# A change to a kernel

A Trainium2 kernel in Tile. Each change is traced through the code before it is run; then its result is given, and at the end why.

## The inputs

From the reference program:

~~~python
D_MODEL = 1024
BATCH = 1
SEQ = 256
DEPTH = 1
CONV_CH = 512
CONV_WIDTH = 31
N_HEADS = 8
N_KV_HEADS = 2
HEAD_DIM = 64
WINDOW = 128
ATTN_BLOCK = 128
N_GROUPS = 4
EXPERTS_PER_GROUP = 8
N_EXPERTS = N_GROUPS * EXPERTS_PER_GROUP
EXPERT_TOP_K = 2
D_FF_EXPERT = 512
MOE_BLOCK = 128
NORM_EPS = 1e-6
Q_DIM = N_HEADS * HEAD_DIM
KV_DIM = N_KV_HEADS * HEAD_DIM
IN_COLS = 2 * CONV_CH + Q_DIM + 2 * KV_DIM + 2 * D_MODEL
GRID_W = 64
CTX_LEN = 256
EPS = 1e-6
AXIS_ROPE_DIM = HEAD_DIM // 2
ROPE_THETA = 10000.0
Q_BLOCK = 128
HY_DIM = D_MODEL // 2
HY_ORDER = 2
HY_SHORT = 3
HY_EMB_BANDS = 16
HY_EMB_DIM = 1 + 2 * HY_EMB_BANDS
HY_FFN = 64
HY_FAST_DECAY = 0.3
HY_SLOW_DECAY = 1.5
HY_TARGET = 1e-2
Q_DIM_2 = N_HEADS * HEAD_DIM
KV_DIM_2 = N_KV_HEADS * HEAD_DIM
HY_COLS = (HY_ORDER + 1) * HY_DIM
GATE_COLS = 2 * D_MODEL
IN_COLS_2 = Q_DIM_2 + 2 * KV_DIM_2 + HY_COLS + GATE_COLS
PEER_HEADS = 8
PEER_N_KEYS = 128
PEER_N_EXPERTS = PEER_N_KEYS * PEER_N_KEYS
PEER_DK = 256
def setup_inputs(seed=0):
    out = dict(first_inputs(seed))
    for name, value in second_inputs(seed + 1).items():
        if name != "x":
            out[name + "_2"] = value
    return out
def setup_inputs(seed=0):
    import zlib
    import numpy as np
    out = dict(_drawn_inputs(seed))
    spreads = {}
    factors = {'g_mix': 2.696,
     'ln_conv_b': 3.033,
     'sinks': 3.08,
     'b_group': 4.952,
     'b_expert': 3.096,
     'norm_mix_g_2': 5.067,
     'norm_ffn_g_2': 23.96,
     'q_norm_g_2': 23.706,
     'k_norm_g_2': 27.862,
     'hy_conv_b_2': 4.854,
     'hf_b1_2': 5.451,
     'hf_b2_2': 5.047,
     'hf_b3_2': 3.728,
     'hf_freq_2': 8.0,
     'final_norm_g_2': 7.849,
     'b_dw': 3.029,
     'ln_conv_g': 4.182}
    for name, (base, spread) in spreads.items():
        noise = np.random.default_rng([zlib.crc32(name.encode()), seed]).standard_normal(out[name].shape)
        drawn = base * np.exp(spread * noise) if base else spread * noise
        out[name] = __import__('jax').numpy.asarray(drawn.astype(out[name].dtype))
    for name, factor in factors.items():
        out[name] = (out[name] * factor).astype(out[name].dtype)
    return out
~~~

## The kernel

This version passes the check below. Parts that the changes do not touch are left out, as marked.

~~~python
import math
from contextlib import ExitStack
import numpy as np
import concourse.bass as bass
import concourse.tile as tile
from concourse import mybir
F32 = mybir.dt.float32
F32R = mybir.dt.float32r
BF = mybir.dt.bfloat16
I32 = mybir.dt.int32
U32 = mybir.dt.uint32
AF = mybir.ActivationFunctionType
# ... lines 13 to 16 left out
D = 1024
S = 256
# ... lines 19 to 22 left out
    o = 0
    for name, n in (("g_mix", 8), ("b_dw", 4), ("w_dw", 124), ("ln_g", 4), ("ln_b", 4),
                    ("g_ffn", 8), ("norm_mix", 8), ("norm_ffn", 8), ("hcw", 36), ("hcb", 12),
                    ("ada_b", 48), ("hfb", 4), ("cc", 16), ("gfin", 8)):
        _CV[name] = (o, n)
        o += n
    return o
NCV = _cv_layout()
_RV = {"sinks": (0, 8), "rb": (8, 36), "qg": (44, 64), "kg": (108, 64)}
NRV = 172
class K:
    NF = 2
    HQ = (0, 2, 3, 3)
    FA = (3, 5, 7)
    F4 = (1, 4, 7, 10, 13)
    def __init__(self, tc, A, out, dbg=None):
        self.tc, self.nc, self.A, self.out, self.dbg = tc, tc.nc, A, out, dbg or {}
        self.n = 0
    def T(self, pool, shape, dt=F32, tag=None, bufs=None):
        self.n += 1
        nm = f"{tag or 't'}_{self.n}"
        kw = {"bufs": bufs} if bufs else {}
        return pool.tile(list(shape), dt, name=nm, tag=tag or nm, **kw)
# ... lines 46 to 51 stand in the diff
        if p is None:
            v = tag[:, :math.prod(shape)]
            if len(shape) == 2:
                v = v.rearrange("p (a b) -> p a b", a=shape[0])
            (eng or self.nc.sync).dma_start(v, src)
            return v
        if self.wrap and self.wi == len(pools):
            self.wpools, self.wrap, self.wi = self.wrap, None, 0
        t = self.T(p, [128, 1024], F32, tag)
        n = 1
        for s in shape:
            n *= s
        v = t[:, :n]
        if len(shape) == 2:
            v = v.rearrange("p (a b) -> p a b", a=shape[0])
        (eng or self.nc.sync).dma_start(v, src)
        return v
    def wsplit(self, w, o=None):
        shp = list(w.shape)
        if o:
            hi, lo = o
        else:
            hi = self.T(self.hp, shp, F32R, "hi")
            lo = self.T(self.hp, shp, F32R, "lo")
        ins = self.nc.scalar.activation(hi, w, AF.Copy)
        self.last_split = self.nc.vector.tensor_tensor(lo, w, hi.bitcast(F32), op=OP.subtract)
        if self.holds:
            h = self.holds.pop(0)
# ... lines 80 to 82 left out
        return hi, lo
# ... lines 84 to 94 left out
    def split(self, pool, src, tag, bufs=None):
        shp = list(src.shape)
        hi = self.T(pool, shp, F32R, tag + "h", bufs)
        lo = self.T(pool, shp, F32R, tag + "l", bufs)
        self.nc.scalar.activation(hi, src, AF.Copy)
        self.nc.vector.tensor_tensor(lo, src, hi.bitcast(F32), op=OP.subtract)
        return hi, lo
    def mm3(self, ps, ah, al, bh, bl, first, last):
        mm = self.nc.tensor.matmul
        ins = mm(ps, ah, bh, start=first, stop=False)
# ... lines 105 to 131 left out
            nc.vector.scalar_tensor_tensor(scr, x, 1.0, x, op0=OP.mult, op1=OP.mult, accum_out=ss)
        else:
            self.last_sq = nc.scalar.activation(scr, x, AF.Square, accum_out=ss)
        if c == 0:
            nc.vector.tensor_scalar(e, ss, 1.0 / D, EPS, op0=OP.mult, op1=OP.add)
        else:
            nc.vector.tensor_scalar(v, ss, 1.0 / D, e, op0=OP.mult, op1=OP.add)
            nc.gpsimd.tensor_tensor(y, v, self.mhalf[:, 0:1], op=OP.pow)
        return self.rq[4]
    def cv(self, name, i=0, n=1):
        o, w = _CV[name]
        return self.cvt[:, o + i:o + i + n]
    def build(self):
        tc, nc, A = self.tc, self.nc, self.A
        with ExitStack() as es:
            keep = es.enter_context(tc.tile_pool(name="keep", bufs=1))
            self.keep = keep
            self.wA = es.enter_context(tc.tile_pool(name="wA", bufs=4))
            self.hp = es.enter_context(tc.tile_pool(name="hp", bufs=3))
            self.pp = es.enter_context(tc.tile_pool(name="pp", bufs=8, space=PSUM))
            self.dp = es.enter_context(tc.tile_pool(name="dp", bufs=1, space=DRAM))
            er = es.enter_context(ExitStack())
# ... lines 154 to 160 stand in the diff
                self.l1 = l1 = pool(e1, "l1")
                self.l2 = pool(e1, "l2")
                ew = ExitStack()
                wB = pool(ew, "wB", 7)
                self.wpools = [(self.wA, "wA")] * 4 + [(wB, "wB")] * 7
                self.h = self.T(l1, [128, 2, D], F32, "h")
                for t in range(2):
                    nc.sync.dma_start(self.h[:, t, :], A["x"][t * 128:(t + 1) * 128, :])
                self.cvt = self.T(l1, [128, NCV], F32, "cv")
                nc.sync.dma_start(self.cvt, A["cvec"])
                self.ident = self.T(keep, [128, 128], F32, "ident")
                nc.scalar.dma_start(self.ident, A["ident"])
                self.mhalf = self.T(keep, [128, 32], F32, "mhalf")
                nc.vector.memset(self.mhalf, -0.5)
                nc.scalar.activation(self.T(keep, [128, 1], F32, "warm"), self.mhalf[:, 0:1], AF.Tanh)
                self.iota = self.T(keep, [128, 128], F32, "iota")
                nc.scalar.dma_start(self.iota, A["iota"].to_broadcast([128, 128]))
                self.rev4 = self.T(keep, [128, 4], F32, "rev4")
                nc.vector.tensor_scalar(self.rev4, self.iota[:, 0:4], -1.0, 4.0, op0=OP.mult, op1=OP.add)
                tri = self.T(l1, [128, 128], F32, "tri")
                nc.scalar.dma_start(tri, A["tri"])
                self.trib, self.oneb = self.T(l1, [128, 128], BF, "trib"), self.T(l1, [128, 128], BF, "oneb")
                self.tri = tri
                self.rv = self.T(l1, [128, NRV], F32, "rv")
                nc.scalar.dma_start(self.rv, A["rvec"].to_broadcast([128, NRV]))
                with ExitStack() as e2:
                    self.m1 = pool(e2, "m1")
                    self.adag = self.ada()
                    self.mix1()
                    self.ada_late()
                with ExitStack() as e2:
                    self.me = pool(e2, "me")
                    self.wE = ExitStack()
                    wC = pool(e2, "wC", 3)
                    self.early = [(self.l2, n) for n in ("kv", "kfc", "kfa0", "kfb0", "kfa1", "kfb1")]
# ... lines 196 to 203 stand in the diff
                    self.m2o = pool(e2, "m2o")
                    self.m2e = ExitStack()
                    self.wpools = [(self.wA, "wA")] * 4 + [(pool(self.m2e, "wD", 3), "wD")] * 3
                    self.m2 = pool(self.m2e, "m2")
                    self.mix2()
                    self.peer_in()
            with ExitStack() as e1:
                self.pb = pool(e1, "pb")
                self.rt = pool(e1, "rt")
                self.gp = pool(e1, "gp", 3)
                self.peer()
    def xT(self, pool, x3, rstd, sc, bi, tag, xr=None, f=None, both=False, x32=None, early=(0,), behind=None):
        nc = self.nc
        fpool = f or pool
        xr = x3 if xr is x3 else self.T(xr or pool, [128, 2, D], F32, "xxr")
        for t in range(2):
            iv = nc.vector.tensor_scalar(xr[:, t, :], x3[:, t, :], rstd[:, t:t + 1], None, op0=OP.mult)
            if behind:
                self.after(iv, behind)
        ia = self.last_sq
        if both:
            hl = self.T(pool, [128, 8, 2, S], F32R, tag)
            hi, lo = hl[:, :, 0], hl[:, :, 1]
        else:
            hi = self.T(pool, [128, 8, S], F32R, tag + "h")
            lo = self.T(pool, [128, 8, S], F32R, tag + "l")
        pv = [self.ps().rearrange("p (a t) -> p a t", a=2) for _ in range(4)]
# ... lines 231 to 237 left out
        holds = [(ia, iv) if e else None for e in early]
        pairs = []
        for k in range(8):
            a, p = k % 2, pv[k % 4][:, k // 4, :]
            if bi:
                if a == 0:
                    f = self.T(fpool, [128, 2, S], F32, "xf", 2)
                i0, ia = ia, nc.scalar.activation(hi[:, k, :], p, AF.Identity, scale=sc(k), bias=bi(k))
# ... lines 246 to 252 left out
                if a:
                    iv = nc.vector.tensor_tensor(lo[:, k - 1:k + 1, :], f, hi[:, k - 1:k + 1, :].bitcast(F32),
                                                 op=OP.subtract)
            else:
                ia = nc.scalar.activation(hi[:, k, :], p, AF.Copy, scale=sc(k))
                iv = nc.vector.scalar_tensor_tensor(lo[:, k, :], p, sc(k), hi[:, k, :].bitcast(F32),
# ... lines 259 to 261 left out
        self.holds = holds + [pairs[q] for q in self.HQ]
# ... lines 263 to 266 left out
        return hl if both else (hi, lo)
    def col_group(self, srcs, xh, xl):
        w = [self.wsplit(self.wload(src, [8, 128])) for src in srcs]
        p = [self.ps()[:, :S] for _ in srcs]
# ... lines 271 to 297 left out
    def ada_late(self):
        for b in self.late:
            self.ada_part(*b)
        self.late = []
    def ada(self):
        nc, A, keep, l1 = self.nc, self.A, self.keep, self.l1
        cst = self.T(l1, [128, 8, 32], F32, "cst")
        nc.vector.memset(cst, 0.0)
        cc = self.cv("cc", 0, 16)
        th = self.T(l1, [128, 16], F32, "cth")
        nc.scalar.activation(th, cc, AF.Tanh, scale=0.5)
        nc.vector.scalar_tensor_tensor(th, th, 1.0, cc, op0=OP.add, op1=OP.mult)
        for i in range(2):
            nc.vector.tensor_scalar(cst[:, :, i], th[:, 8 * i:8 * i + 8], 0.5, None, op0=OP.mult)
        self.modT = self.T(keep, [128, 48, 2], F32, "modT")
        for b in range(4):
            w = []
            for u in range(4):
                w.append(self.wload(A["ada"][4 * b + u].rearrange("p (k c) -> p k c", k=2), [2, 512]))
                if u == 1:
                    p = self.ps()
                if u % 2:
                    for k in range(2 * u - 2, 2 * u + 2):
                        g = k % 4
                        ins = nc.tensor.matmul(p[32 * g:32 * g + 32, :], cst[:, k, :], w[k // 2][:, k % 2, :],
                                               start=k < 4, stop=k >= 4)
                        if b > 1:
                            self.after(ins, self.routed)
                if u == 1 and b < 2:
# ... lines 327 to 333 stand in the diff
    def ada_part(self, b, sx):
        nc = self.nc
        q = self.ps()
        for a in range(4):
            ins = nc.tensor.transpose(q[:, a * 128:(a + 1) * 128], sx[:, a * 128:(a + 1) * 128], self.ident)
            if b > 1:
                self.after(ins, self.gathered_pe)
        for i in range(2):
            nc.vector.tensor_reduce(
                self.modT[:, 4 * b:4 * b + 4, i],
                q.rearrange("p (a g r) -> p a g r", a=4, g=4)[:, :, :, i], axis=AX.X, op=OP.add)
    def ada_end(self):
        self.ada_late()
        self.ma = self.T(self.keep, [128, 3, 8], F32, "ma")
        self.ada_vec(0, 16, 2, ((8, 0, "norm_mix"), (8, 1, "norm_mix")), 0)
        self.nc.vector.tensor_tensor(self.ma[:, 0, :], self.ma[:, 0, :], self.cv("gfin", 0, 8), op=OP.mult)
    def ada_vec(self, lo, hi, n, parts=(), i0=0):
        nc, m = self.nc, self.modT
        nc.vector.tensor_tensor(m[:, lo:hi, 0:n], m[:, lo:hi, 0:n],
                                self.cv("ada_b", lo, hi - lo)[:, :, None].to_broadcast([128, hi - lo, n]), op=OP.add)
        for i, (o, c, nm) in enumerate(parts):
            nc.vector.scalar_tensor_tensor(self.ma[:, i0 + i, :], m[:, o:o + 8, c], 1.0, self.cv(nm, 0, 8),
                                           op0=OP.add, op1=OP.mult)
    def ada_row(self):
# ... lines 358 to 360 left out
        th = self.T(self.hp, [128, D], F32, "lo")
# ... lines 362 to 383 left out
    def mix1(self):
        nc, m1, A = self.nc, self.m1, self.A
        ws = A["ws1"]
        wi = [0]
        def nxt():
            wi[0] += 1
            return ws[wi[0] - 1]
        self.ada_on, self.ada_n, self.ada_to, self.late = False, 0, 8, []
        for c, t in ((0, 0), (1, 0), (0, 1), (1, 1)):
            rstd = self.rms_part(m1, self.h, t, c, "r1", c == 1)
        x32 = self.T(m1, [128, 8, S], F32, "x32")
        xh, xl = self.xT(m1, self.h, rstd, lambda k: self.cv("g_mix", k), None, "x", x32=x32, early=(1,))
        nc.gpsimd.tensor_copy(self.trib, self.tri)
        nc.gpsimd.memset(self.oneb, 1.0)
        vt = self.T(m1, [128, 4, 30 + S], F32, "vt")
        nc.vector.memset(vt[:, :, 0:30], 0.0)
        acc = self.T(m1, [128, 4, S], F32, "acc")
        b2 = self.T(m1, [128, 4], F32, "b2")
# ... lines 402 to 418 left out
        def pace():
            for _ in range(6):
# ... lines 421 to 423 left out
        for i in range(4):
            if i == 1:
                self.pace = pace
            pa = self.col_tile(nxt().rearrange("p (k c) -> p k c", k=8), xh, xl)
            pg = self.col_tile(nxt().rearrange("p (k c) -> p k c", k=8), xh, xl)
            th = self.T(m1, [128, S], F32, "th", 2)
# ... lines 430 to 432 left out
        qT = self.T(m1, [128, 4, S], F32, "qT")
        for j in range(4):
            p = self.col_tile(nxt().rearrange("p (k c) -> p k c", k=8), xh, xl)
            nc.scalar.activation(qT[:, j, :], p, AF.Copy)
        kT = self.T(m1, [128, S], F32, "kT")
        p = self.col_tile(nxt().rearrange("p (k c) -> p k c", k=8), xh, xl)
        nc.scalar.activation(kT, p, AF.Copy)
        v = self.T(m1, [128, 2, 128], F32, "v")
        w = self.wload(nxt().rearrange("p (k c) -> p k c", k=8), [8, 128])
# ... lines 442 to 450 left out
        th = self.T(m1, [128, 16, S], F32, "thg")
        for j in range(16):
            src = nxt().rearrange("p (k c) -> p k c", k=8)
# ... lines 454 to 457 left out
        for g in (cg, self.ag):
            for _ in g:
# ... lines 460 to 462 left out
        mh = self.T(m1, [128, 8, S], F32R, "xh")
        ml = self.T(m1, [128, 8, S], F32R, "xl")
        for jj in range(4):
            for _ in range(2):
                self.ada_step()
            wa = self.wsplit(self.wload(nxt(), [1024]))
# ... lines 469 to 472 left out
        for _ in lg:
            pass
        for jj in range(4):
            wc = self.wsplit(self.wload(nxt(), [1024]))
            self.ada_step()
            for a in range(2):
                j = 2 * jj + a
                self.merge_b(j, wc, a, convh, convl, th[:, j, :], th[:, 8 + j, :], mh, ml, m1)
# ... lines 481 to 484 left out
        def more():
            x = self.T(m1, [128, 2, 2, 512], F32R, "x32")
            return x[:, 0], x[:, 1]
        self.tokmajor_out(nxt, mh, ml, fin, more)
# ... lines 489 to 506 left out
    def tokmajor_out(self, nxt, mh, ml, fin, more):
        def part(w, kk, t, p):
            wh, wl = w
            s = slice(t * 128, (t + 1) * 128)
            for a in range(2):
                k = 2 * kk + a
                self.mm3(p[t], mh[:, k, s], ml[:, k, s], wh[:, a, :], wl[:, a, :], k == 0, k == 7)
        for c in range(2):
            p = [self.ps(), self.ps()]
            ws = []
            for kk in range(4):
                ws.append(self.wsplit(self.wload(nxt().rearrange("p (k c) -> p k c", k=2), [2, 512]),
                                      more() if kk == 3 else None))
                if kk < 2:
                    for t in range(2):
                        part(ws[kk], kk, t, p)
            for t in range(2):
                for kk in (2, 3):
                    part(ws[kk], kk, t, p)
                fin(t, c, p[t])
    def conv_ln(self, acc):
        nc, m1 = self.nc, self.m1
        chl = self.T(m1, [128, 2, 4, S], F32R, "pT")
        ch, cl = chl[:, 0], chl[:, 1]
        yield ch, cl
        ones = self.T(m1, [128, 128], F32, "ones")
# ... lines 533 to 536 left out
        mu = self.T(m1, [128, S], F32, "mu")
# ... lines 538 to 540 left out
        sq = self.T(m1, [128, 4, S], F32, "xxr")
# ... lines 542 to 549 left out
        rs = self.rsqrt(m1, pv, 0.25 / 512, [128, 2])
        dg = self.T(m1, [128, 2, 128], F32, "dg")
# ... lines 552 to 559 left out
        hb = self.T(m1, [128, 8], F32, "hb")
        nc.vector.tensor_scalar(hb[:, 0:4], self.cv("ln_g", 0, 4), 0.5, None, op0=OP.mult)
        nc.vector.tensor_scalar(hb[:, 4:8], self.cv("ln_b", 0, 4), 0.5, None, op0=OP.mult)
        for i in range(4):
            th = self.T(m1, [128, S], F32, "th", 2)
            z = self.T(m1, [128, S], F32, "z", 3)
# ... lines 566 to 571 left out
    def attn1(self, qT, kT, v):
        nc, m1, A = self.nc, self.m1, self.A
        bias = self.T(m1, [128, 8, S], F32, "alibi")
        nc.scalar.dma_start(bias, A["alibi"])
        oh = self.T(m1, [128, 4, S], F32R, "oh")
        ol = self.T(m1, [128, 4, S], F32R, "ol")
        yield oh, ol
        for n in range(2):
# ... lines 580 to 582 left out
            sc = self.T(m1, [128, 8, S], F32, "xxr")
            for jj in range(2):
                pp = [self.ps().rearrange("p (a k) -> p a k", a=2) for _ in range(2)]
# ... lines 586 to 596 left out
            mx = self.T(m1, [128, 8], F32, "mx", 2)
# ... lines 598 to 600 left out
            nm = self.T(m1, [128, 8], F32, "nm", 2)
            nc.vector.tensor_scalar(nm, mx, -1.0, None, op0=OP.mult)
            ds = self.T(m1, [128, 8], F32, "ds", 2)
            nc.vector.tensor_tensor(ds, sk, mx, op=OP.subtract)
            se = self.T(m1, [128, 8], F32, "se", 2)
            nc.scalar.activation(se, ds, AF.Exp)
            sm = self.T(m1, [128, 8], F32, "sm", 2)
# ... lines 608 to 614 left out
            r = self.T(m1, [128, 8], F32, "rc", 2)
# ... lines 616 to 623 left out
            pT = self.T(m1, [128, 2, 8, 128], F32, "pT")
# ... lines 625 to 643 left out
    def moe(self, wC):
        nc, me, A = self.nc, self.me, self.A
# ... lines 646 to 648 left out
        xT = self.T(me, [128, 8, S], F32, "XT", 2)
        pl = [self.ps(), self.ps()]
        pv = [self.ps().rearrange("p (a t) -> p a t", a=2) for _ in range(4)]
# ... lines 652 to 662 left out
        L = self.T(me, [128, 2, 36], F32, "L")
# ... lines 664 to 668 left out
        xh = self.T(me, [128, 2, D], F32R, "xnh")
        xl = self.T(me, [128, 2, D], F32R, "xnl")
# ... lines 671 to 675 left out
        def v(shape, dt=F32):
            return self.T(me, [128] + shape, dt)
        self.ada_on, self.ada_to = True, 16
        for _ in range(8):
# ... lines 680 to 713 left out
        R = v([2, 32])
# ... lines 715 to 717 left out
        def weights():
            if not weighted:
                weighted.append(1)
                first = nc.vector.tensor_copy(cnt, pr[:, 64:96])
                self.after(first, self.last_sel)
                nc.scalar.activation(ge, gd, AF.Exp)
                self.after(nc.vector.tensor_reduce(gs, ge, axis=AX.X, op=OP.add), first)
                nc.vector.reciprocal(pg, gs)
                w2, w1 = v([2, 2]), v([2])
                self.after(tt(w1, tv[:, :, 1], tv[:, :, 0], op=OP.subtract), first)
                nc.scalar.activation(w1, w1, AF.Exp)
                ts(gs, w1, 1.0, None, op0=OP.add)
                nc.vector.reciprocal(gs, gs)
                tt(w2[:, :, 0], gs, pg, op=OP.mult)
                tt(w2[:, :, 1], w2[:, :, 0], w1, op=OP.mult)
                tt(W, M, w2[:, :, 0:1].to_broadcast([128, 2, 32]), op=OP.mult)
                tt(M2, M2, w2[:, :, 1:2].to_broadcast([128, 2, 32]), op=OP.mult)
                tt(W, W, M2, op=OP.add)
                nc.vector.tensor_reduce(cmax, cnt, axis=AX.X, op=OP.max)
                nc.vector.tensor_copy(cmi, cmax)
            return W
        def low():
            prev = self.last_sel
            while parts:
                lk, hk, r, xk = parts.pop(0)
                ins = stt(lk, hk, r, xk, op0=OP.mult, op1=OP.subtract)
                self.after(ins, prev)
                prev = self.last_sel = ins
        self.R, self.W, self.cnt, self.cmi, self.xnh, self.xnl = R, W, cnt, cmi, xh, xl
        wg = A["w_gate"].rearrange("e (p k) f -> e p k f", p=128)
        wu = A["w_up"].rearrange("e (p k) f -> e p k f", p=128)
# ... lines 749 to 766 stand in the diff
                if e < hi:
                    back(e)
                    mid = self.expert_mid(st)
                    if pend:
                        self.combine(*pend)
                        pend = None
                    if e % 2 == 0:
                        sws.append(self.selw(cur[1], e % 4))
                    if e % 4 == 2 and e + 2 < 32:
                        nxt = group(e + 2)
                    back(e, True)
                if e > lo and e % 2 == 0:
# ... lines 779 to 790 stand in the diff
            if self.wrap or bg and steps * 2 >= (e + 1 - e0) * 3 or again and fresh:
                return
            if not bg:
                e0 = e
                self.open_bp()
                bg = self.background()
            fresh = next(bg, True)
            steps += 1
        first = self.gather(R[:, :, 0:4], lambda: weights()[:, :, 0:4], low=low)
        self.ada_end()
        r = self.wi % len(self.wpools)
        pools = self.wpools[r:] + self.wpools[:r] + wC
# ... lines 803 to 829 stand in the diff
                stt(x, cnt, lim, x, op0=OP.is_gt, op1=OP.add)
            nc.vector.tensor_copy(c0, x)
            for sh in (1, 2, 4, 8, 16):
                nc.vector.tensor_copy(c1[:, :sh], c0[:, :sh])
                tt(c1[:, sh:], c0[:, sh:], c0[:, :32 - sh], op=OP.add)
                c0, c1 = c1, c0
            tt(ex, c0, x, op=OP.subtract)
            for j in range(7):
                ts(oh, c0, float(j), None, op0=OP.is_gt)
                stt(oh, ex, float(j), oh, op0=OP.is_le, op1=OP.mult)
                s8 = ov[:, 7 + j, 0:8]
                tt(pr, oh, iota[:, 0:32], op=OP.mult)
                nc.vector.tensor_reduce(s8[:, 0:1], pr, axis=AX.X, op=OP.add)
                ts(bk, ex, -64.0, 64.0 * (j + 1), op0=OP.mult, op1=OP.add)
                tt(bk, bk, oh, op=OP.mult)
                nc.vector.tensor_reduce(s8[:, 1:2], bk, axis=AX.X, op=OP.add)
                nc.vector.tensor_reduce(s8[:, 2:3], oh, axis=AX.X, op=OP.add)
                ts(s8[:, 2:3], s8[:, 2:3], 1000.0, -1000.0, op0=OP.mult, op1=OP.add)
                tt(s8[:, 2:3], s8[:, 2:3], s8[:, 1:2], op=OP.subtract)
                rj, wj = [ov[:, 7 + j, 8 + 2 * i:10 + 2 * i][:, :, None] for i in range(2)]
                for t in range(2):
                    tt(pr, oh, self.R[:, t, :], op=OP.mult)
                    nc.vector.tensor_reduce(rj[:, t, :], pr, axis=AX.X, op=OP.add)
                    tt(pr, oh, self.W[:, t, :], op=OP.mult)
                    nc.vector.tensor_reduce(wj[:, t, :], pr, axis=AX.X, op=OP.add)
                ts(rj, rj, s8[:, 2:3], None, op0=OP.add)
                ei = ov[:, 7 + j, 16:17].bitcast(I32)
                nc.vector.tensor_copy(ei, s8[:, 0:1])
                e = nc.values_load(ei[0:1, 0:1], engines=[mybir.EngineType.SP], min_val=0, max_val=31)
                t = self.T(self.hp, [128, D], F32, "lo")
                XT, sw = self.gather(rj, lambda: wj, [self.T(self.hp, [128, 128], F32R, "lo"), t[:, 0:128], t[:, 512:D]])
                def part(w, a, n):
                    return w[bass.ds(e, 1), :, a:a + n, :].rearrange("a p k f -> p (a k) f")
# ... lines 863 to 869 stand in the diff
        tt = nc.vector.tensor_tensor
        n = R4.shape[2]
        sh = [128, 2, n, 64]
        if own:
            sg, sw = [x.rearrange("p (t e s) -> p t e s", t=2, e=n) for x in own[:2]]
            XT = own[2].rearrange("p (k s) -> p k s", k=8)
        else:
            sg = self.T(me, [128, 2, 4, 64], F32R, "selg", 2)[:, :, 0:n, :]
            sw = self.T(me, [128, 2, 4, 64], F32, "selw", 2)[:, :, 0:n, :]
            XT = self.T(me, [128, 8, 256], F32, "XT", 2)[:, :, 0:64 * n]
        self.last_sel = tt(sg, self.iota[:, None, None, 1:65].to_broadcast(sh), R4[:, :, :, None].to_broadcast(sh), op=OP.is_equal)
        if low:
            low()
        W4 = W4()
        tt(sw, sg.bitcast(F32), W4[:, :, :, None].to_broadcast(sh), op=OP.mult)
        pk = []
        def part(k, t, x, first, last):
            r = sg[:, t].rearrange("p e s -> p (e s)")
            self.gathered_pe = nc.tensor.matmul(pk[k // 2][:, k % 2, :], x[:, t, k * 128:(k + 1) * 128], r,
                                                start=first, stop=last)
        def out(k):
            self.last_act = nc.scalar.activation(XT[:, k, :], pk[k // 2][:, k % 2, :], AF.Copy, scale=self.cv("g_ffn", k))
        def bank():
            pk.append(self.ps().rearrange("p (a s) -> p a s", a=2)[:, :, 0:64 * n])
        if low:
            prev = None
            for t, x in ((0, self.xnh), (1, self.xnh), (0, self.xnl), (1, self.xnl)):
                for k in range(8):
                    if len(pk) <= k // 2:
                        bank()
                    last = x is self.xnl and t == 1
                    part(k, t, x, prev is None or x is self.xnh and t == 0 and k % 2 == 0,
                         last and k % 2 == 1)
                    if prev:
                        self.after(self.gathered_pe, prev)
                    prev = self.gathered_pe
                    if last and k % 2:
                        out(k - 1)
                        out(k)
        else:
            for k2 in range(4):
                bank()
                for k in (2 * k2, 2 * k2 + 1):
                    for t in range(2):
                        part(k, t, self.xnh, t == 0, False)
                        part(k, t, self.xnl, False, t == 1)
                for k in (2 * k2, 2 * k2 + 1):
                    out(k)
        return XT, sw
    def selw(self, sw, i, n=2):
        nc, me = self.nc, self.me
        s2 = self.T(me, [128, 2, 2, 64], F32, "sel2", 2)
        for a in range(2):
            nc.vector.tensor_copy(s2[:, :, a, :], sw[:, :, i + (1 - a if n == 2 else 0), :])
        p = self.ps().rearrange("p (o t) -> p o t", o=2)
        for o in range(2):
            for t in range(2):
                src = sw[:, t, i:i + 2, :] if o == 0 and n == 2 else s2[:, t]
                nc.tensor.transpose(p[:, o, t * 128:(t + 1) * 128], src.rearrange("p a s -> p (a s)"), self.ident)
        o = self.T(me, [128, 2, S], F32R, "selwT", 2)
        nc.vector.tensor_scalar(o, p, 0.0, None, op0=OP.not_equal)
        w = self.T(me, [128, 2], F32, "slotw", 3)
        nc.vector.tensor_reduce(w, p, axis=AX.X, op=OP.add)
# ... lines 933 to 943 stand in the diff
                    nc.tensor.matmul(p[64 * s:64 * s + 64, :], XT[:, k, :], w[s][:, a, :],
                                     start=k == 0, stop=k == 7)
        ex = self.T(me, [128, 512], F32, "ex", 2)
        nc.scalar.activation(ex, p, AF.Copy)
        return ex
    def expert_mid(self, ex):
        nc, me = self.nc, self.me
        p = self.ps().rearrange("p (j s) -> p j s", j=4)
        for j in range(4):
            nc.tensor.transpose(p[:, j, :], ex[:, j::4], self.ident)
        th = self.T(me, [128, 4, 64], F32, "eth")
        nc.scalar.activation(th, p[:, :, 0:64], AF.Tanh, scale=0.5)
        nc.vector.scalar_tensor_tensor(th, th, 1.0, p[:, :, 0:64], op0=OP.add, op1=OP.mult)
        m = self.T(me, [128, 4, 64], F32, "em", 2)
        nc.vector.scalar_tensor_tensor(m, th, 0.5, p[:, :, 64:128], op0=OP.mult, op1=OP.mult)
        return m
    def expert_down(self, m, d, odd, sw, y=None):
        nc, me = self.nc, self.me
        p = self.ps()
        for j in range(4):
            w = self.wload(d(j), [1024])
            for s in (odd, 1 - odd):
                r = 64 * (s ^ odd)
                nc.tensor.matmul(p[r:r + 64, :], m[:, j, :], w[:, 512 * s:512 * s + 512], start=j == 0, stop=j == 3)
        if y is None:
            y = [self.T(me, [128, 2, 512], F32R, "ey" + n) for n in "hl"]
        for s in range(2):
            r = slice(64 * (s ^ odd), 64 * (s ^ odd) + 64)
            w = sw[1][r, s:s + 1]
            nc.scalar.activation(y[0][r, s, :], p[r, :], AF.Copy, scale=w)
            nc.vector.scalar_tensor_tensor(y[1][r, s, :], p[r, :], w, y[0][r, s, :].bitcast(F32),
                                           op0=OP.mult, op1=OP.subtract)
        return y
    def combine(self, y, sw, n=2):
        nc = self.nc
        for t in range(2):
            for s in range(2):
                r = slice(0, 128) if n == 2 else slice(64 * s, 64 * s + 64)
                p = self.ps()
                for i in range(2):
                    nc.tensor.matmul(p, sw[0][r, s, t * 128:(t + 1) * 128], y[i][r, s, :], start=i == 0, stop=i == 1)
                hh = self.h[:, t, s * 512:(s + 1) * 512]
                nc.vector.tensor_tensor(hh, hh, p, op=OP.add)
    def background(self):
        nc, A, l1, hp = self.nc, self.A, self.l2, self.hp
        bp = self.bp
# ... lines 990 to 992 left out
        cx, ss = [], self.T(bp, [128, 2], F32, "css")
        for t in range(2):
            c = self.T(hp, [128, D], F32, "hi")
            nc.scalar.dma_start(c, A["ctx"][t * 128:(t + 1) * 128, :])
            sq = self.T(hp, [128, D], F32, "lo")
# ... lines 998 to 1001 left out
        rs = self.rsqrt(bp, ss, 1.0 / D, [128, 2])
# ... lines 1003 to 1006 left out
        for k2 in range(4):
            if k2 % 2 == 0:
                hc.append(self.T(hp, [128, 4, S], F32, "lo"))
# ... lines 1010 to 1019 left out
        kc = self.T(bp, [128, 2, 128], F32, "sa", 1)
        for i in range(2):
            w = self.T(hp, [128, 8, 128], F32, "hi")
# ... lines 1023 to 1031 left out
        sq = self.T(bp, [128, 2, 128], F32, "sn", 1)
        nc.scalar.activation(sq, kc, AF.Square)
        s4 = self.T(bp, [128, 4], F32, "kcs")
        nc.vector.tensor_reduce(s4, sq.rearrange("p t (h d) -> p (t h) d", h=2), axis=AX.X, op=OP.add)
        r4 = self.rsqrt(bp, s4, 1.0 / 64, [128, 4], tag="rs4")
# ... lines 1037 to 1046 left out
        zT = self.T(bp, [33, S], F32, "zT")
        nc.scalar.dma_start(zT, A["zT"])
        wf = self.T(bp, [64, 192], F32, "wf")
        nc.scalar.dma_start(wf, A["hfw"])
        hb = self.cv("hfb", 0, 4)[0:64]
        cur, w = zT, wf[0:33, 0:64]
        for i in range(3):
            p = self.ps()[0:64, :S]
            nc.tensor.matmul(p, w, cur, start=True, stop=True)
            a = self.T(bp, [64, S], F32, "sa", 1)
            n = self.T(bp, [64, S], F32, "sn", 1)
# ... lines 1058 to 1063 left out
            cur = self.T(bp, [64, S], F32, "sh", 2)
            nc.scalar.activation(cur, a, AF.Sin)
            if i < 2:
                w = wf[:, 64 * (i + 1):64 * (i + 2)]
            yield True
        dec = self.T(bp, [128, 2, 512], F32, "dec")
        nc.scalar.dma_start(dec, A["decay"])
        FK = self.T(bp, [128, 2, 640], F32, "FK")
        nc.scalar.dma_start(FK, A["dftk"])
        ones = self.T(bp, [128, 128], F32, "ones")
# ... lines 1074 to 1076 left out
        for o in range(2):
            rsk = self.T(hp, [128, 2, 512], F32, "lo")
            rn, sk = rsk[:, 0], rsk[:, 1]
            nc.scalar.dma_start(sk, A["skip"][o:o + 1, :].to_broadcast([128, 512]))
            ab = self.T(bp, [128, 512], F32, "ab", 1)
            fb = []
            w4 = self.T(hp, [64, 2, 512], F32, "hi")
            nc.scalar.dma_start(w4, A["hfw4"][:, 1024 * o:1024 * o + 1024].rearrange("p (a c) -> p a c", a=2))
            for dr in range(2):
                f = self.T(hp, [128, 2, 512], F32, "hi")
                for t in range(2):
                    p = self.ps()
                    nc.tensor.matmul(p, cur[:, t * 128:(t + 1) * 128], w4[:, dr, :], start=True, stop=True)
# ... lines 1090 to 1094 left out
                    else:
                        aa = self.T(bp, [128, 512], F32, "aa", 1)
# ... lines 1097 to 1104 left out
            sm = self.T(hp, [128, 2, 512], F32, "lo")
            df = self.T(hp, [128, 2, 512], F32, "lo")
# ... lines 1107 to 1121 left out
    def mix2(self):
# ... lines 1123 to 1125 left out
        wi = [0]
        def nxt():
            wi[0] += 1
            return ws[wi[0] - 1]
# ... lines 1130 to 1134 left out
        for t in range(2):
            o = slice(t, t + 1)
            scr = self.T(self.hp, [128, D], F32, "lo")
# ... lines 1138 to 1146 left out
            last = nc.gpsimd.tensor_tensor(rs[:, o], v[:, o], self.mhalf[:, o], op=OP.pow)
# ... lines 1148 to 1159 left out
        for u in range(4):
            wh, wl = self.wsplit(self.wload(nxt().rearrange("p (k c) -> p k c", k=2), [2, 512]))
# ... lines 1162 to 1169 left out
        for u in range(2):
            wh, wl = self.wsplit(self.wload(nxt().rearrange("p (k c) -> p k c", k=4), [4, 256]))
# ... lines 1172 to 1200 left out
        late = []
        for i in range(12):
            p = self.col_tile(nxt().rearrange("p (k c) -> p k c", k=8), xh, xl)
            if len(late) > 1 or late and i > 7:
                turn(*late.pop(0))
# ... lines 1206 to 1210 left out
            if i < 8:
                late.append((i, z))
# ... lines 1213 to 1217 left out
        for j in range(16):
# ... lines 1219 to 1222 left out
            p = self.col_tile(nxt().rearrange("p (k c) -> p k c", k=8), xh, xl)
            nc.scalar.activation(th[:, j, :], p, AF.Tanh, scale=0.5)
        self.pace = None
        for _ in ag:
# ... lines 1227 to 1229 left out
        for jj in range(4):
            wa = self.wsplit(self.wload(nxt(), [1024]))
# ... lines 1232 to 1235 left out
        for _ in hg:
            pass
        hh, hl = self.hy
        for jj in range(4):
            wh = self.wsplit(self.wload(nxt(), [1024]))
# ... lines 1241 to 1246 left out
        self.m2e.close()
        self.wpools = [(self.wA, "wA")]
# ... lines 1249 to 1259 left out
        self.tokmajor_out(nxt, mh, ml, fin, more)
    def attn2(self, qk, rope):
# ... lines 1262 to 1291 left out
        for _ in range(4):
# ... lines 1293 to 1344 left out
        for i in range(len(units) + 3):
            if i > 2:
                values(*units[i - 3], pT.pop(i - 3))
            if 1 < i <= len(units) + 1:
                pT[i - 2] = turn(P.pop(i - 2))
# ... lines 1350 to 1400 left out
    NB = [16, 8, 8, 4, 4, 2, 2, 2] + [1] * 8
# ... lines 1402 to 1414 left out
    def peer(self):
# ... lines 1416 to 1429 left out
        late = None
# ... lines 1431 to 1435 left out
        first = dict(enumerate(self.col_group([A["wq"][m].rearrange("p (k c) -> p k c", k=8) for m in range(self.NF)],
                                              xh, xl)))
        x32 = self.T(self.px, [128, 8, S], F32, "x32")
        for m in range(16):
# ... lines 1440 to 1443 left out
            if m in first:
                p = first[m]
# ... lines 1446 to 1449 left out
            if late:
                score(*late)
            late = (m, q, kt[:, m % 8, :])
            if m == 4:
                tt(x32, xh.bitcast(F32), xl.bitcast(F32), op=OP.add)
        score(*late)
        for _ in range(3):
# ... lines 1457 to 1459 left out
        self.wpools = [(self.wA, "wA")] * 4 + [(self.hp, "hi")] * 3 + [(self.hp, "lo")] * 3
        self.wi = 0
# ... lines 1462 to 1483 left out
        for c in range(128):
            if c < self.C0:
                for _ in range(2 if c < 12 else 1):
                    next(rg, 0)
            else:
                if c == self.C0:
                    for _ in rg:
# ... lines 1491 to 1504 left out
        acc = [self.ps()[:, :S] for _ in range(8)]
# ... lines 1506 to 1540 left out
        for _ in ga:
# ... lines 1542 to 1603 left out
    def gathered(self):
# ... lines 1605 to 1617 left out
        def add(i):
            nonlocal acc
            s, j = i // J, i % J
            t, a, w = buf.pop(i)[:, D:], self.ga[:, s, j:j + 1], self.gw[:, s, j:j + 1]
# ... lines 1622 to 1642 left out
    def routing(self, halves, Sc):
# ... lines 1644 to 1678 left out
        for t in range(2):
# ... lines 1680 to 1711 left out
            st = [sum(self.NB[:i]) for i in range(9)]
            ts(fa, p, float(st[1]), None, op0=OP.is_ge)
            for i in range(2, 8):
                stt(fa, p, float(st[i]), fa, op0=OP.is_ge, op1=OP.add)
            yield
            ts(fb, p, float(st[8] - 1), 0.0, op0=OP.subtract, op1=OP.max)
            tt(bf["a"], fa, fb, op=OP.add)
            ts(fb, p, float(st[1]), float(self.NB[0] // self.NB[1]), op0=OP.is_ge, op1=OP.mult)
            for i in range(2, 9):
                stt(fb, p, float(st[i]), fb, op0=OP.is_ge, op1=OP.add)
# ... lines 1722 to 1726 left out
            ts(fb, p, float(st[8]), 0.0, op0=OP.subtract, op1=OP.max)
# ... lines 1728 to 1762 left out
    def gbuild(self, B):
# ... lines 1764 to 1786 left out
        nxt = [prep(0)]
        def step(i, c0):
            l, r = nxt[0]
# ... lines 1790 to 1792 left out
            nxt[0] = prep(i + 1)
# ... lines 1794 to 1804 left out
def _consts():
# ... lines 1806 to 1810 left out
    lo, hi = math.log(1e-2) / 1.5, math.log(1e-2) / 0.3
    deltas = np.abs(np.linspace(lo, hi, 512, dtype=np.float32))
# ... lines 1813 to 1846 left out
    tiles = []
# ... lines 1848 to 1920 left out
    tiles = rows_k(q2, 2) + rows_k(w2[:, 512:768], 4)
# ... lines 1922 to 1950 left out
~~~

## The check

Each version is built for the chip and then run in the instruction-level simulator with its race detector on. The run must end, and the outputs must be finite and agree with the reference within bounds. A version can fail by a data race, a semaphore race, a deadlock, NaN or inf, wrong values, a read of memory that it has not written, or a refusal by the build. The simulator fills memory that was never written with NaN and refuses most reads of bytes that still belong to an earlier tile. Tile gives a tile its slot at its first write; tiles of one tag take their slots in the order in which the code first writes them, while other ready work may be reordered; a deadlock over slots is found when the kernel is built.

## Change 1, to the kernel above

~~~diff
--- before.py
+++ after.py
@@ -46,6 +46,8 @@
     def ps(self, dt=F32):
         return self.T(self.pp, [128, 512], dt, "ps")
     def wload(self, src, shape, eng=None):
+        if self.ahead:
+            return self.ahead.pop(0)
         pools = self.wpools
         p, tag = pools[self.wi % len(pools)]
         self.wi += 1
@@ -154,7 +156,7 @@
             self.rpool = lambda n: er.enter_context(tc.tile_pool(name=n, bufs=1, side="right"))
             self.wi = 0
             self.pace = self.wrap = self.pe_hold = None
-            self.holds = []
+            self.holds, self.ahead = [], []
             def pool(st, name, bufs=1):
                 return st.enter_context(tc.tile_pool(name=name, bufs=bufs, reuse_waits="tile"))
             with ExitStack() as e1:
@@ -196,8 +198,12 @@
                     self.early += [(pool(self.wE, "wE", 4), "wE")] * 4 + [(self.hp, "hi")] * 3 + [(self.hp, "lo")] * 3
                     def late():
                         self.wE.close()
-                        self.bp = pool(e2, "bp")
-                    self.open_bp = late
+                        self.bpe = e2.enter_context(ExitStack())
+                        self.bp = pool(self.bpe, "bp")
+                    def branch():
+                        self.bpe.close()
+                        return pool(e2, "wF")
+                    self.open_bp, self.open_wf = late, branch
                     self.moe([(wC, "wC")] * 3)
                 ew.close()
                 with ExitStack() as e2:
@@ -327,7 +333,7 @@
                     self.ada_late()
                 if u < 3:
                     yield
-            sx = self.T(self.m1 if b < 2 else self.me, [128, 512], F32, "adas", 2)
+            sx = self.T(*((self.m1, [128, 512], F32, "adas") if b < 2 else (self.me, [128, 512], F32, "ex")), 2)
             nc.scalar.activation(sx, p, AF.Copy)
             self.late.append((b, sx))
             yield
@@ -749,18 +755,18 @@
         wd = A["w_down"].rearrange("e (p j) d -> e p j d", p=128)
         def gu(e):
             return [lambda kq, w=w: w[e][:, 2 * kq:2 * kq + 2, :] for w in (wg, wu)]
-        def experts(lo, hi, pre=None, cur=None):
+        def experts(lo, hi, cur=None, pend=None):
             def group(e):
                 return self.gather(R[:, :, e:e + 4], lambda: weights()[:, :, e:e + 4])
             bb = nc.cur_bb
             traced = len(bb.bb.instructions)
             cur = nxt = cur or group(lo)
-            sws, mid, pend, y = [], None, None, None
+            sws, mid, y = [], None, None
             for e in range(lo, hi + 1):
                 if e < hi:
                     if e % 4 == 0 and e > lo:
                         cur = nxt
-                    st = self.expert_up(*gu(e), cur[0][:, :, (e % 4) * 64:(e % 4) * 64 + 64], pre if e == lo else None)
+                    st = self.expert_up(*gu(e), cur[0][:, :, (e % 4) * 64:(e % 4) * 64 + 64])
                 if e > lo:
                     y = self.expert_down(mid, lambda j: wd[e - 1][:, j, :], (e - 1) % 2, sws[0],
                                          y if e % 2 == 0 else None)
@@ -779,12 +785,13 @@
                     if pend:
                         self.combine(*pend)
                     pend = y, sws.pop(0)
-            self.combine(*pend)
+            if hi == 32:
+                self.combine(*pend)
             q = [i for i in bb.bb.instructions[traced:] if i.engine == mybir.EngineType.PE]
             for i, j in zip(q, q[1:]):
                 self.tc.add_manual_dep(j, i.name, mybir.DependencyInfo(
                     mybir.DependencyClass.NoSync, mybir.DependencyReason.DATA), reason="issue order")
-            return nxt
+            return nxt, pend
         bg, steps, fresh, e0 = None, 0, False, 0
         def back(e, again=False):
             nonlocal bg, steps, fresh, e0
@@ -803,27 +810,29 @@
         self.wi = 0
         self.wpools = 2 * (pools + self.early)
         self.wrap = pools
-        cur = experts(0, 28, cur=first)
+        cur, pend = experts(0, 28, first)
         for _ in bg:
             pass
         many = nc.values_load(cmi[0:1, 0:1], min_val=0, max_val=S)
         pools = self.wpools
         self.wi = 0
-        pre = [self.up_load(*gu(28), kq) for kq in range(4)]
-        self.wpools = pools[-3:]
-        self.overflow(many, wg, wu, wd)
-        self.wpools, self.wi = pools, 8
+        wf = self.open_wf()
+        self.wpools = pools + [(wf, "wG%d" % i) for i in range(2)]
+        ahead = [w for e, n in ((28, 4), (29, 4)) for kq in range(n) for w in self.up_load(*gu(e), kq)]
+        self.wpools = [(wf, "wF%d" % i) for i in range(2)]
+        self.overflow(many, wg, wu, wd, wf)
+        self.wpools, self.wi, self.ahead = pools, 0, ahead
         self.gf = self.T(self.hp, [128, D], F32, "hi")
         nc.sync.dma_start(self.gf, A["gfin"].to_broadcast([128, D]))
         self.gf2 = self.T(self.hp, [128, D], F32, "hi")
         nc.vector.tensor_tensor(self.gf2, self.gf, self.gf, op=OP.mult)
-        experts(28, 32, pre, cur)
-    def overflow(self, many, wg, wu, wd):
+        experts(28, 32, cur, pend)
+    def overflow(self, many, wg, wu, wd, wf):
         nc, me = self.nc, self.me
         tt, ts, stt = nc.vector.tensor_tensor, nc.vector.tensor_scalar, nc.vector.scalar_tensor_tensor
         with self.tc.If(many > 64):
             cnt, iota = self.cnt, self.iota
-            ov = self.T(self.hp, [128, 32, 32], F32, "hi")
+            ov = self.T(wf, [128, 32, 32], F32, "ov")
             x, c0, c1, ex, oh, pr, bk = [ov[:, i, :] for i in range(7)]
             ts(x, cnt, 64.0, None, op0=OP.is_gt)
             for lim in (128.0, 192.0):
@@ -863,7 +872,8 @@
                 st = self.expert_up(lambda kq: part(wg, 2 * kq, 2), lambda kq: part(wu, 2 * kq, 2), XT)
                 m = self.expert_mid(st)
                 sw = self.selw(sw, 0, 1)
-                y = self.expert_down(m, lambda i: part(wd, i, 1).rearrange("p k f -> p (k f)"), 0, sw)
+                y = [self.T(self.hp, [128, 2, 512], F32R, "hi") for _ in range(2)]
+                self.expert_down(m, lambda i: part(wd, i, 1).rearrange("p k f -> p (k f)"), 0, sw, y)
                 self.combine(y, sw, 1)
     def gather(self, R4, W4, own=None, low=None):
         nc, me = self.nc, self.me
@@ -933,11 +943,11 @@
         return o, w
     def up_load(self, g, u, kq):
         return [self.wload(f(kq), [2, 512]) for f in (g, u)]
-    def expert_up(self, g, u, XT, pre=None):
+    def expert_up(self, g, u, XT):
         nc, me = self.nc, self.me
         p = self.ps()
         for kq in range(4):
-            w = pre[kq] if pre else self.up_load(g, u, kq)
+            w = self.up_load(g, u, kq)
             for a in range(2):
                 k = 2 * kq + a
                 for s in range(2):
~~~

### Trace

1. Hunks in order.
- `wload`: returns `self.ahead.pop(0)` while the list is non-empty.
- `build`: `ahead` starts empty. `bp` now has its own stack `bpe`; `branch()` closes it and opens pool `wF`.
- `ada`: for b >= 2, `sx` moves from tag `adas` to tag `ex` of `me`, both 2 bufs, shape [128,512].
- `experts`: `pre` goes; `pend` enters and is returned. The final combine runs only at `hi == 32`.
- Caller: 16 loads ahead over 14 slots plus `wG0`, `wG1`. `overflow` uses `wF0`, `wF1`.
- `overflow`: `ov` moves to `wf`; `y` comes from tag `hi` of `hp`.
- `expert_up`: `pre` goes.

2. Does the pop order match the consuming order? `ahead` is filled for e=28, kq 0..3, then e=29, each as `[g, u]`: 16 views of [128,2,512]. In `experts(28, 32, ...)`, e=28 runs `expert_up` (8 wloads) and skips `expert_down` because `e > lo` is false. At e=29, `expert_up` takes the next 8. Only then does `expert_down(28)` call `wload` for [1024], with the list empty. In between, `back(28)` meets an exhausted `bg`, so `next(bg, True)` traces nothing. `combine`, `selw` and `expert_mid` load nothing, and `group` is not called at e=28 or 30. The 16 pops match src and shape.

3. Does `overflow` pop from the list by mistake? The loads build a local `ahead`; `self.ahead` is assigned after `overflow` returns. Its own loads, 8 + 4 per j, alternate `wF0`/`wF1` from wi=16. `self.wrap` is None once the first wrap was reached, so no early switch occurs. Each `wF` tile is read by matmuls traced directly after its load, so one buffer per tag blocks nothing.

4. Slots of the ahead loads. `pools` has 4 `wA`, 7 `wB`, 3 `wC` = 14, each tag with as many bufs as entries. Ahead loads 0..13 take one slot each once the tiles of expert 27 and earlier are released; those readers come before. Loads 14 and 15 take `wG0`, `wG1`. After `overflow`, wi=0.
- down(28): entries 0..3, read by up(28), already traced.
- up(30): entries 4..11, of which 4..7 were read by up(28) and 8..11 by up(29).
- down(29): entries 12, 13, 0, 1, read by up(29) and down(28).
- up(31) and down(30), down(31) go on the same way.
Every slot waited for has its readers earlier in the PE chain. No cycle.

5. `pend` now lives across the `If`. It holds `eyh`, `eyl` (one buffer each in `me`) and the `selwT` tile of experts 26 and 27. Its readers are in `combine`, traced at e=28 after the `If`, and ordered there because `hh` is also updated in the overflow's `combine`. Any tile of tag `eyh` inside the `If` would deadlock. `y = [self.T(self.hp, [128, 2, 512], F32R, "hi") for _ in range(2)]` passed to `expert_down` skips `if y is None`, so none is made.

6. Same question for `selwT`, 2 bufs, with seven `selw` calls in the `If`. At entry, pair (24,25) has been combined, so one slot is free and one is held. Overflow j=0 takes the free one. j=1 needs a slot: a slot comes from a pool of free ones at first write, so it is the one that j=0's `combine` releases, inside the same block. A strict rotation would instead demand the held slot and deadlock; the allocator works with free slots, so this closes. `slotw` has 3 bufs, and pend's is last read in `expert_down(27)`. `sel2` is read only by transposes already traced. After the `If`, `combine(*pend)` precedes `selw` of 28, and at e=29 `y` is None, so new `eyh`/`eyl` follow the released ones.

7. The `hi` slots: 3 bufs. `ov` has left the tag. Each j takes two; j=1's second waits for j=0's `combine`, which needs nothing of j=1. `gf` and `gf2` come after in tag order. The `lo` tag is unchanged. Size: 2*512*4 = 4096 bytes, the size of the other `hi` tiles. With odd=0, `expert_down` writes rows 64s..64s+63 of plane s, and `combine` with n=1 reads `y[i][r, s, :]` over those same rows. No unwritten byte is read.

8. `adas` to `ex`. In `T(*(...), 2)` the five values are pool, shape, dt, tag, bufs. `sx` for b=2 and b=3 take both `ex` slots and are read by the transposes of `ada_part`, run from `ada_end`. `ada_end` is traced before `experts(0, 28, first)`, so expert 0's `ex` write simply waits for those transposes. They wait on `gathered_pe` of the first gather, traced earlier still. No `ex` tile of an expert precedes them. No cycle.

9. Is `bp` dead when closed? `for _ in bg: pass` runs the generator out before `open_wf`. Later `back` calls trace nothing. `mix2` runs after the old `bp` would have closed too. Closing order is `bpe`, then `wF` opens above `me` and `wC`, with `wE` already closed: stack order holds. Writes into the reused bytes wait for the old tiles through the pool's dependencies; semaphores are generated by the framework.

10. Space. `wF` holds wG0, wG1, wF0, wF1 and ov (32*32*4): 5 * 4096 = 20480 bytes. Printed `bp` tags: sa 1024, sn 1024, sh 2048, zT 1024, wf 768, dec 4096, FK 5120, ones 512, ab 2048, aa 2048 = 19712, with small and left-out ones on top. `me` loses tag `adas`, 2*2048 = 4096 bytes. The region that held `bp` thus offers at least 23808 bytes, more than 20480.

11. Operands and chains. `ov` on VectorE and the int32 view for `values_load` keep shape and dtype; `ei` is still written before it. ScalarE writes `y[0]`, VectorE `y[1]`, from PSUM to SBUF, one PSUM input each, which the Trainium skill's PSUM page permits. The manual PE edges cover only instructions of one `experts` call in one block, and the moved `combine` is inside the second.

12. Values. `h` receives overflow sums before the pair (26,27) instead of after: rounding only. At hi=28 no combine is lost, since the returned `pend` is combined at e=28; at 32 the last is combined. `overflow` reads `R`, `W`, `xnh`, `xnl`, never `h` as an input to routing.

13. Weighing. No fault was found. The riskiest new access is the `selwT` tile held over the `If`, closed by taking slots from the free ones, with `combine(y, sw, 1)` giving back the other each trip. Next is `eyh`/`eyl`, closed by the `y` passed in from `hp`. The space sum closes with over 3 KiB spare. The forecast is a pass.

Verdict before the run: it passes the check (chance of passing: 82 in 100).

### Result

The version deadlocked.

~~~text
DeadlockException: Deadlock detected!
Tile wC_1419_6464 (needed by I-6465, InstDMACopy from kernel.py::69) is waiting for a slot of tag 'wC' of pool 'wC' (bufs=3); all of that tag's slots are held by wC_1140_5079, wC_1141_5081, wC_1142_5083.
Tile wA_1405_6417 (needed by I-6418, InstDMACopy from kernel.py::69) is waiting for a slot of tag 'wA' of pool 'wA' (bufs=4); all of that tag's slots are held by wA_1132_5063, wA_1133_5065, wA_1134_5067, wA_1135_5069.
Tile wB_1402_6405 (needed by I-6406, InstDMACopy from kernel.py::69) is waiting for a slot of tag 'wB' of pool 'wB' (bufs=7); all of that tag's slots are held by wB_1129_5057, wB_1130_5059, wB_1131_5061, wB_1136_5071, wB_1137_5073, wB_1138_5075, wB_1139_5077.
Tile selwT_1167_5237 (needed by I-5089, BassTileConditionalBlock from kernel.py::833) is waiting for a slot of tag 'selwT' of pool 'me' (bufs=2); only 1 of that tag's slots is held (by selwT_1091_4881), but this control-flow block can't start until as many are free as its body uses.
If the tiles on a line above must be live at the same time, raise bufs= for their tag or give some of them another tag.
  line 1957, in kernel: with tile.TileContext(nc, schedule_with_timeline_sim=True) as tc:
~~~

## Trying a fix

The block from kernel.py::833, I-5089, needs both `selwT` slots of `me` free before it starts; `selwT_1091_4881` holds one. Counting `self.T` calls from the sixteen ahead loads identifies `selwT_1167` as the tile of the first overflow `selw`. The held tile belongs to experts 26 and 27: with `if hi == 32:`, their combine now follows the block. It waits for the block, which waits for its slot. Step 6 reused slots inside the body but missed the reservation at entry. The `wA`, `wB` and `wC` lines are later loads waiting for tiles 1129 to 1142, the ahead loads read after the block. The overflow selector needs a slot not held by `pend`. Tag `hi` has three and `y` takes two; extra `selwT` buffers might also be claimed by the body.

~~~diff
--- before.py
+++ after.py
@@ -937,5 +937,5 @@
                 src = sw[:, t, i:i + 2, :] if o == 0 and n == 2 else s2[:, t]
                 nc.tensor.transpose(p[:, o, t * 128:(t + 1) * 128], src.rearrange("p a s -> p (a s)"), self.ident)
-        o = self.T(me, [128, 2, S], F32R, "selwT", 2)
+        o = self.T(*((me, [128, 2, S], F32R, "selwT", 2) if n == 2 else (self.hp, [128, 2, S], F32R, "hi")))
         nc.vector.tensor_scalar(o, p, 0.0, None, op0=OP.not_equal)
         w = self.T(me, [128, 2], F32, "slotw", 3)
~~~

The body no longer uses `selwT`, so `pend` can cross it. Each trip takes three `hi` tiles, one selector and two for `y`, all released by its combine; `gf` and `gf2` come later. The 2048-byte selector fits a 4096-byte slot, so no space is added. The block may now need all three `hi` slots at entry, but printed readers of earlier ones precede it. A left-out holder, or a fault hidden by the deadlock, remains the risk. Chance of passing: 83 in 100.

The patched version passed the check.

The run confirms that the patched version builds and meets the check's bounds; it was not run on a chip. The patch cures the fault for the check: the body no longer asks for a `selwT` slot, and the whole change stays. It gives up the overlap of one overflow trip's selector with the combine of the trip before, as a trip now fills all three `hi` slots.

## Why change 1 failed

The rule that decides comes from the message: a control-flow block "can't start until as many are free as its body uses". It applies at entry, so slots that the body itself releases do not help.

Traced after the block, the pair's `combine` cannot give the slot back before the block starts. Its matmuls, which read the selector, write tiles of tag `ps`, and the block's body takes tiles of that tag too. Tiles of one tag are first written in the order of the code, so those matmuls come after the block. Before the change, `self.combine(*pend)` ran at the end of the first `experts` call and freed the slot before the block.

On a chip. The build stops while the instructions are being ordered, so no program exists and nothing reaches a chip.

The trace in hindsight. Step 6 went wrong. It reached the right tile and count, then closed with "a slot comes from a pool of free ones at first write, so it is the one that j=0's `combine` releases, inside the same block". That assumed that tiles inside the `If` take slots one by one, as in straight code. The printed code gave the numbers: `"selwT", 2`, a loop `for j in range(7)` with a `selw` each, and one tile live in `pend`. Two plus one exceeds two.

Step 4's "No cycle" holds for the weight tags themselves: their lines appear because the readers of the fourteen tiles all stand behind a block that never starts. Step 5's move of `y` out of `eyh` and `eyl` was sound, and the same care was due to `selwT`. Its reason for the order of `pend`'s readers was not enough: the updates of `hh` order the adds, while the matmuls that read the selector are held by the order of the `ps` tiles. Step 13 named this tile as the riskiest access and rested on the same false closure.

To carry over. When a change keeps a tile live across a Tile `If` whose body does not use it, add such live tiles of each tag to the slots that the block's body uses of that tag, and compare the sum with `bufs`. Releases inside the body do not count towards its start.
